# Filler matmuls on the TensorEngine in the waits around the normalisation sums

A Trainium2 kernel in raw Bass, reviewed for correctness before it was run.

## The reference

~~~python
import math
import jax, jax.numpy as jnp
from jax import lax
import numpy as np
D_MODEL = 1024
BATCH = 1
SEQ = 128
DEPTH = 2
DEC_BATCH = 1
DEC_SEQ = 256
PAST_LEN = 128
GRID_W = 64
EPS = 1e-6
N_MOD = 6
POOL_GROUPS = 4
POOL_WINDOWS = (2, 4, 8, 16)
POOL_DIM = D_MODEL // 2
POOL_GROUP_DIM = POOL_DIM // POOL_GROUPS
ATT_HEADS = 4
ATT_QK_DIM = 64
ATT_V_DIM = 2 * ATT_QK_DIM
ATT_QK_TOTAL = ATT_HEADS * 2 * ATT_QK_DIM
ATT_DIM = ATT_HEADS * ATT_V_DIM
ROPE_BASE = 10000.0
Q_BLOCK = 128
SSD_DIM = D_MODEL // 2
SSD_HEAD_DIM = 64
SSD_HEADS = SSD_DIM // SSD_HEAD_DIM
SSD_GROUPS = 2
SSD_STATE = 128
SSD_CONV_W = 3
SSD_CHUNK = 128
SSD_XBC_DIM = SSD_DIM + 2 * SSD_GROUPS * SSD_STATE
MIX_DIM = POOL_DIM + ATT_DIM + SSD_DIM
IN_SIZES = (POOL_DIM, ATT_QK_TOTAL, ATT_QK_TOTAL, ATT_DIM, SSD_DIM, SSD_XBC_DIM, 2 * SSD_HEADS)
IN_DIM = sum(IN_SIZES)
FFN_DIM = ((8 * D_MODEL // 3 + 127) // 128) * 128
FFN_CONV_W = 3
kernel_name = 'hybrid_flow_prefix_trunk'
def split_sizes(x, sizes, axis=-1):
    idx, acc = [], 0
    for s in sizes[:-1]:
        acc += s
        idx.append(acc)
    return jnp.split(x, idx, axis=axis)
def rmsnorm(x, g):
    xf = x.astype(jnp.float32)
    y = xf * lax.rsqrt(jnp.mean(xf * xf, axis=-1, keepdims=True) + EPS)
    return (y * g.astype(jnp.float32)).astype(x.dtype)
def dwconv_centred(x, w, b):
    k = w.shape[0]
    y = lax.conv_general_dilated(x, w[:, None, :].astype(x.dtype), window_strides=(1,),
                                 padding=[(k // 2, k // 2)],
                                 dimension_numbers=('NWC', 'WIO', 'NWC'),
                                 feature_group_count=x.shape[-1])
    return y + b.astype(x.dtype)
def multiscale_pool_mixer(u, pool_w, pool_scale):
    b, n, _ = u.shape
    uf = u.astype(jnp.float32).reshape(b, n, POOL_GROUPS, POOL_GROUP_DIM)
    cs = jnp.concatenate([jnp.zeros_like(uf[:, :1]), jnp.cumsum(uf, axis=1)], axis=1)
    half = jnp.array([w // 2 for w in POOL_WINDOWS], jnp.int32)
    t = jnp.arange(n, dtype=jnp.int32)[:, None]
    lo = jnp.clip(t - half, 0, n - 1)
    hi = jnp.clip(t + half - 1, 0, n - 1)
    g = jnp.arange(POOL_GROUPS, dtype=jnp.int32)[None, :]
    win_sum = cs[:, hi + 1, g, :] - cs[:, lo, g, :]
    count = (hi - lo + 1).astype(jnp.float32)[None, :, :, None]
    pooled = (win_sum / count - uf).astype(u.dtype)
    mixed = jnp.einsum('blgd,gde->blge', pooled, pool_w) * pool_scale.reshape(POOL_GROUPS, POOL_GROUP_DIM)
    return mixed.reshape(b, n, POOL_DIM)
def axial_rope_angles(n_tokens):
    rows = n_tokens // GRID_W
    row = jnp.repeat(jnp.arange(rows), GRID_W).astype(jnp.float32)
    col = jnp.tile(jnp.arange(GRID_W), rows).astype(jnp.float32)
    half = ATT_QK_DIM // 2
    inv = ROPE_BASE ** (-jnp.arange(0, half, 2, dtype=jnp.float32) / half)
    return row[:, None] * inv, col[:, None] * inv
def rope_rotate(x, ang):
    x1, x2 = jnp.split(x, 2, axis=-1)
    cos = jnp.cos(ang).astype(x.dtype)
    sin = jnp.sin(ang).astype(x.dtype)
    return jnp.concatenate([x1 * cos - x2 * sin, x2 * cos + x1 * sin], axis=-1)
def apply_axial_rope(x, ang_row, ang_col):
    half = ATT_QK_DIM // 2
    ar = ang_row[None, :, None, None, :]
    ac = ang_col[None, :, None, None, :]
    return jnp.concatenate([rope_rotate(x[..., :half], ar), rope_rotate(x[..., half:], ac)], axis=-1)
def diff_attention(q, k, v, lam):
    b, nq = q.shape[:2]
    nblk = nq // Q_BLOCK
    qb = jnp.moveaxis(q.reshape(b, nblk, Q_BLOCK, ATT_HEADS, 2, ATT_QK_DIM), 1, 0)
    scale = ATT_QK_DIM ** -0.5
    def block(qi):
        s = jnp.einsum('bqhmd,bkhmd->bhmqk', qi, k, preferred_element_type=jnp.float32) * scale
        p = jax.nn.softmax(s, axis=-1)
        a = p[:, :, 0] - lam * p[:, :, 1]
        return jnp.einsum('bhqk,bkhd->bqhd', a.astype(v.dtype), v)
    o = lax.map(block, qb)
    return jnp.moveaxis(o, 0, 1).reshape(b, nq, ATT_HEADS, ATT_V_DIM)
def segsum(a):
    q = a.shape[-1]
    x = jnp.broadcast_to(a[..., None], a.shape + (q,))
    x = jnp.where(jnp.tril(jnp.ones((q, q), bool), -1), x, 0.0)
    s = jnp.cumsum(x, axis=-2)
    return jnp.where(jnp.tril(jnp.ones((q, q), bool)), s, -jnp.inf)
def ssd_chunked_scan(x, dt, a, bm, cm, h0):
    b, n, h, pdim = x.shape
    nc, q = n // SSD_CHUNK, SSD_CHUNK
    xdt = (x.astype(jnp.float32) * dt[..., None]).reshape(b, nc, q, h, pdim)
    bc = bm.astype(jnp.float32).reshape(b, nc, q, h, SSD_STATE)
    cc = cm.astype(jnp.float32).reshape(b, nc, q, h, SSD_STATE)
    adt = (dt * a).reshape(b, nc, q, h).transpose(0, 3, 1, 2)
    a_cs = jnp.cumsum(adt, axis=-1)
    decay_in = jnp.exp(segsum(adt))
    y_diag = jnp.einsum('bclhn,bcshn,bhcls,bcshp->bclhp', cc, bc, decay_in, xdt)
    decay_to_end = jnp.exp(a_cs[..., -1:] - a_cs)
    chunk_states = jnp.einsum('bclhn,bhcl,bclhp->bchpn', bc, decay_to_end, xdt)
    chunk_decay = jnp.exp(a_cs[..., -1])
    def step(state, inp):
        st, dec = inp
        return state * dec[..., None, None] + st, state
    h_final, h_enter = lax.scan(step, h0.astype(jnp.float32),
                                (jnp.moveaxis(chunk_states, 1, 0), jnp.moveaxis(chunk_decay, 2, 0)))
    h_enter = jnp.moveaxis(h_enter, 0, 1)
    y_off = jnp.einsum('bclhn,bchpn,bhcl->bclhp', cc, h_enter, jnp.exp(a_cs))
    return (y_diag + y_off).reshape(b, n, h, pdim), h_final
def ssd_mixer(z, xbc, dt_raw, p, h0_f, h0_b):
    b, n, _ = xbc.shape
    xbc = jax.nn.silu(dwconv_centred(xbc, p['ssd_conv_w'], p['ssd_conv_b']))
    xs, bs, cs = split_sizes(xbc, (SSD_DIM, SSD_GROUPS * SSD_STATE, SSD_GROUPS * SSD_STATE))
    rep = SSD_HEADS // SSD_GROUPS
    x = xs.reshape(b, n, SSD_HEADS, SSD_HEAD_DIM)
    bm = jnp.repeat(bs.reshape(b, n, SSD_GROUPS, SSD_STATE), rep, axis=2)
    cm = jnp.repeat(cs.reshape(b, n, SSD_GROUPS, SSD_STATE), rep, axis=2)
    dt = jax.nn.softplus(dt_raw.astype(jnp.float32).reshape(b, n, 2, SSD_HEADS)
                         + p['ssd_dt_bias'].astype(jnp.float32))
    a = -jnp.exp(p['ssd_A_log'].astype(jnp.float32))
    y_f, h_f = ssd_chunked_scan(x, dt[:, :, 0], a[0], bm, cm, h0_f)
    flip = lambda t: jnp.flip(t, axis=1)
    y_b, h_b = ssd_chunked_scan(flip(x), flip(dt[:, :, 1]), a[1], flip(bm), flip(cm), h0_b)
    y = y_f + flip(y_b) + p['ssd_D'].astype(jnp.float32)[:, None] * x.astype(jnp.float32)
    yz = y.reshape(b, n, SSD_DIM) * jax.nn.silu(z.astype(jnp.float32))
    yz = yz.reshape(b, n, SSD_GROUPS, SSD_DIM // SSD_GROUPS)
    yz = yz * lax.rsqrt(jnp.mean(yz * yz, axis=-1, keepdims=True) + EPS)
    out = yz.reshape(b, n, SSD_DIM) * p['ssd_norm_g'].astype(jnp.float32)
    return out.astype(z.dtype), h_f, h_b
def trunk_layer(x, mod, p, lidx, rope_ang, ctx_kv, h0):
    b, n, _ = x.shape
    sh1, sc1, g1, sh2, sc2, g2 = jnp.split(mod[:, None, :].astype(x.dtype), N_MOD, axis=-1)
    h = rmsnorm(x, p['norm1_g']) * (1 + sc1) + sh1
    u, q, k, v, z, xbc, dt_raw = split_sizes(h @ p['w_in'], IN_SIZES)
    o_pool = multiscale_pool_mixer(u, p['pool_w'], p['pool_scale'])
    q = q.reshape(b, n, ATT_HEADS, 2, ATT_QK_DIM)
    k = k.reshape(b, n, ATT_HEADS, 2, ATT_QK_DIM)
    v = v.reshape(b, n, ATT_HEADS, ATT_V_DIM)
    if ctx_kv is None:
        k_keys, v_keys = k, v
    else:
        ang_r, ang_c = rope_ang
        q = apply_axial_rope(q, ang_r, ang_c)
        k_keys = jnp.concatenate([ctx_kv[0].astype(k.dtype), apply_axial_rope(k, ang_r, ang_c)], axis=1)
        v_keys = jnp.concatenate([ctx_kv[1].astype(v.dtype), v], axis=1)
    lam_init = 0.8 - 0.6 * math.exp(-0.3 * lidx)
    lp = p['att_lambda'].astype(jnp.float32)
    lam = jnp.exp(jnp.sum(lp[0] * lp[1])) - jnp.exp(jnp.sum(lp[2] * lp[3])) + lam_init
    o_att = diff_attention(q, k_keys, v_keys, lam)
    o_att = (rmsnorm(o_att, p['att_subln_g']) * (1 - lam_init)).reshape(b, n, ATT_DIM)
    o_ssd, h_f, h_b = ssd_mixer(z, xbc, dt_raw, p, h0[0], h0[1])
    gate_pool, gate_att, gate_ssd = jnp.split(jax.nn.sigmoid(h @ p['w_gate'] + p['b_gate']), 3, axis=-1)
    wb_pool, wb_att, wb_ssd = split_sizes(p['w_branch'], (POOL_DIM, ATT_DIM, SSD_DIM), axis=0)
    merged = gate_pool * (o_pool @ wb_pool) + gate_att * (o_att @ wb_att) + gate_ssd * (o_ssd @ wb_ssd)
    x = x + g1 * (merged @ p['w_out'])
    h2 = rmsnorm(x, p['norm2_g']) * (1 + sc2) + sh2
    up = dwconv_centred(h2 @ p['ffn_w_up'], p['ffn_conv_w'], p['ffn_conv_b'])
    a_gate, a_val = jnp.split(up, 2, axis=-1)
    x = x + g2 * ((jax.nn.silu(a_gate) * a_val) @ p['ffn_w_down'])
    return x, k, v, h_f, h_b
def setup_inputs(seed: int = 0) -> dict:
    key = jax.random.key(seed)
    keys = list(jax.random.split(key, 40))
    f32 = jnp.float32
    def nrm(shape, scale):
        return scale * jax.random.normal(keys.pop(), shape, f32)
    dt_init = jnp.exp(jax.random.uniform(keys.pop(), (DEPTH, 2, SSD_HEADS), f32,
                                         math.log(1e-3), math.log(1e-1)))
    a_init = jax.random.uniform(keys.pop(), (DEPTH, 2, SSD_HEADS), f32, 1.0, 16.0)
    return {
        'x_prompt': nrm((BATCH, SEQ, D_MODEL), 1.0),
        'x_sample': nrm((DEC_BATCH, DEC_SEQ, D_MODEL), 1.0),
        'c': nrm((DEC_BATCH, D_MODEL), 1.0),
        'cache_attn_k': nrm((DEC_BATCH, DEPTH, PAST_LEN, ATT_HEADS, 2, ATT_QK_DIM), 1.0),
        'cache_attn_v': nrm((DEC_BATCH, DEPTH, PAST_LEN, ATT_HEADS, ATT_V_DIM), 1.0),
        'state_ssd': nrm((DEC_BATCH, DEPTH, 2, SSD_HEADS, SSD_HEAD_DIM, SSD_STATE), 0.1),
        'c_ctx': nrm((D_MODEL,), 1.0),
        'w_mod': nrm((DEPTH, D_MODEL, N_MOD * D_MODEL), 0.5 * D_MODEL ** -0.5),
        'b_mod': nrm((DEPTH, N_MOD * D_MODEL), 0.02),
        'norm1_g': 1.0 + nrm((DEPTH, D_MODEL), 0.05),
        'w_in': nrm((DEPTH, D_MODEL, IN_DIM), D_MODEL ** -0.5),
        'pool_w': nrm((DEPTH, POOL_GROUPS, POOL_GROUP_DIM, POOL_GROUP_DIM), POOL_GROUP_DIM ** -0.5),
        'pool_scale': 1.0 + nrm((DEPTH, POOL_DIM), 0.1),
        'att_lambda': nrm((DEPTH, 4, ATT_QK_DIM), 0.1),
        'att_subln_g': 1.0 + nrm((DEPTH, ATT_V_DIM), 0.05),
        'ssd_conv_w': nrm((DEPTH, SSD_CONV_W, SSD_XBC_DIM), SSD_CONV_W ** -0.5),
        'ssd_conv_b': nrm((DEPTH, SSD_XBC_DIM), 0.02),
        'ssd_dt_bias': dt_init + jnp.log(-jnp.expm1(-dt_init)),
        'ssd_A_log': jnp.log(a_init),
        'ssd_D': 1.0 + nrm((DEPTH, SSD_HEADS), 0.1),
        'ssd_norm_g': 1.0 + nrm((DEPTH, SSD_DIM), 0.05),
        'w_gate': nrm((DEPTH, D_MODEL, 3 * D_MODEL), D_MODEL ** -0.5),
        'b_gate': nrm((DEPTH, 3 * D_MODEL), 0.02),
        'w_branch': nrm((DEPTH, MIX_DIM, D_MODEL), POOL_DIM ** -0.5),
        'w_out': nrm((DEPTH, D_MODEL, D_MODEL), D_MODEL ** -0.5),
        'norm2_g': 1.0 + nrm((DEPTH, D_MODEL), 0.05),
        'ffn_w_up': nrm((DEPTH, D_MODEL, 2 * FFN_DIM), D_MODEL ** -0.5),
        'ffn_conv_w': nrm((DEPTH, FFN_CONV_W, 2 * FFN_DIM), FFN_CONV_W ** -0.5),
        'ffn_conv_b': nrm((DEPTH, 2 * FFN_DIM), 0.02),
        'ffn_w_down': nrm((DEPTH, FFN_DIM, D_MODEL), FFN_DIM ** -0.5),
        'final_norm_g': 1.0 + nrm((D_MODEL,), 0.05),
    }
def reference(x_prompt, x_sample, c, cache_attn_k, cache_attn_v, state_ssd, c_ctx, w_mod, b_mod,
              norm1_g, w_in, pool_w, pool_scale, att_lambda, att_subln_g, ssd_conv_w, ssd_conv_b,
              ssd_dt_bias, ssd_A_log, ssd_D, ssd_norm_g, w_gate, b_gate, w_branch, w_out, norm2_g,
              ffn_w_up, ffn_conv_w, ffn_conv_b, ffn_w_down, final_norm_g):
    params = [dict(norm1_g=norm1_g[l], w_in=w_in[l], pool_w=pool_w[l], pool_scale=pool_scale[l],
                   att_lambda=att_lambda[l], att_subln_g=att_subln_g[l], ssd_conv_w=ssd_conv_w[l],
                   ssd_conv_b=ssd_conv_b[l], ssd_dt_bias=ssd_dt_bias[l], ssd_A_log=ssd_A_log[l],
                   ssd_D=ssd_D[l], ssd_norm_g=ssd_norm_g[l], w_gate=w_gate[l], b_gate=b_gate[l],
                   w_branch=w_branch[l], w_out=w_out[l], norm2_g=norm2_g[l], ffn_w_up=ffn_w_up[l],
                   ffn_conv_w=ffn_conv_w[l], ffn_conv_b=ffn_conv_b[l], ffn_w_down=ffn_w_down[l])
              for l in range(DEPTH)]
    xp = x_prompt
    h0_zero = jnp.zeros((x_prompt.shape[0], SSD_HEADS, SSD_HEAD_DIM, SSD_STATE), jnp.float32)
    new_k, new_v, new_s = [], [], []
    for l in range(DEPTH):
        mod_ctx = jax.nn.silu(c_ctx)[None, :] @ w_mod[l] + b_mod[l]
        xp, k_l, v_l, hf_l, hb_l = trunk_layer(xp, mod_ctx, params[l], l, None, None, (h0_zero, h0_zero))
        new_k.append(k_l)
        new_v.append(v_l)
        new_s.append(jnp.stack([hf_l, hb_l], axis=1))
    xs = x_sample
    rope_ang = axial_rope_angles(x_sample.shape[1])
    for l in range(DEPTH):
        mod_lat = jax.nn.silu(c) @ w_mod[l] + b_mod[l]
        xs = trunk_layer(xs, mod_lat, params[l], l, rope_ang,
                         (cache_attn_k[:, l], cache_attn_v[:, l]),
                         (state_ssd[:, l, 0], state_ssd[:, l, 1]))[0]
    y_prompt = rmsnorm(xp, final_norm_g)
    y_sample = rmsnorm(xs, final_norm_g)
    new_cache_attn_k = jnp.stack(new_k, axis=1)
    new_cache_attn_v = jnp.stack(new_v, axis=1)
    new_state_ssd = jnp.stack(new_s, axis=1)
    return (y_prompt, y_sample, new_cache_attn_k, new_cache_attn_v, new_state_ssd)
_drawn_inputs = setup_inputs
def setup_inputs(seed=0):
    import zlib
    import numpy as np
    out = dict(_drawn_inputs(seed))
    spreads = {}
    factors = {'pool_scale': 2.791,
     'att_lambda': 4.583,
     'att_subln_g': 6.529,
     'ssd_D': 5.996,
     'ssd_norm_g': 5.215,
     'b_gate': 8.0,
     'norm2_g': 2.805,
     'ffn_conv_b': 7.504}
    for name, (base, spread) in spreads.items():
        noise = np.random.default_rng([zlib.crc32(name.encode()), seed]).standard_normal(out[name].shape)
        drawn = base * np.exp(spread * noise) if base else spread * noise
        out[name] = __import__('jax').numpy.asarray(drawn.astype(out[name].dtype))
    for name, factor in factors.items():
        out[name] = (out[name] * factor).astype(out[name].dtype)
    return out
~~~

## The kernel before

This version passed the check below.

Parts that the change does not touch are left out, as marked.

~~~python
from contextlib import ExitStack
import numpy as np
import concourse.bass as bass
from concourse import mybir
F32 = mybir.dt.float32
F32R = mybir.dt.float32r
ALU = mybir.AluOpType
ACT = mybir.ActivationFunctionType
AX = mybir.AxisListType
P = 128
D = 1024
KT = D // P
DEPTH = 2
SEQ, LAT, PAST = 128, 256, 128
GRID_W = 64
EPS = 1e-6
CTX0 = LAT
T = CTX0 + SEQ
SEGS = ((0, LAT), (CTX0, T))
(A0, A1), (B0, B1) = SEGS
CHUNK0 = (0, P, CTX0)
NCH = 3
HEADS = 4
QK = 64
SCALE = QK ** -0.5
SSD_H, SSD_P, SSD_G = 8, 64, 2
WINDOWS = (2, 4, 8, 16)
PADL = 8
ULAT, UCTX = PADL, PADL + LAT + 2 * PADL
UW = UCTX + SEQ + PADL
FFN = ((8 * D // 3 + 127) // 128) * 128
FT = FFN // P
NEG = -1e30
TINY = 1e-37
XBC, UU, QQ, KK, VV, ZZ, GATE, BRANCH, OUT, UP, DOWN = (
    "xbc", "u", "q", "k", "v", "z", "gate", "branch", "out", "up", "down")
GROUPS = ([(XBC, j) for j in range(8)] + [(UU, j) for j in range(4)] + [(QQ, j) for j in range(4)]
# ... lines 38 to 40 left out
NG = len(GROUPS)
G_OF = {g: i for i, g in enumerate(GROUPS)}
BANKS = 4
LN_EXP = "natural_log_exp_and_others"
TANH_EXP = "exp_and_others"
DOWN_CUTS = ((0, 8), (8, 15), (15, FT))
UNITS = ([(XBC, j, 0) for j in range(8)] + [(UU, j, 0) for j in range(4)] + [(QQ, j, 0) for j in range(4)]
# ... lines 48 to 51 left out
NU = len(UNITS)
U_OF = {u: i for i, u in enumerate(UNITS)}
AHEAD = 3
NRAW, NMOD, NHL = 4, 2, 3
JOINT = 3
LEFT = (KT - 2) * P
POOLED_SQ = KT - 2
MODT = 6 * KT
MOD_HEAD = 2 * KT
MOD_G2 = 5 * KT
PE_SCALE = (2, 4)
DVE_AFFINE = (5, 7)
NWT = 2
UP0 = U_OF[(UP, 0, 0)]
DOWN0 = U_OF[(DOWN, 0, 0)]
PREP = DOWN0 + MOD_HEAD + 2
MIX0 = U_OF[(ZZ, 0, 0)]
UU0, BRANCH0, OUT0 = U_OF[(UU, 0, 0)], U_OF[(BRANCH, 0, 0)], U_OF[(OUT, 0, 0)]
ROWS_FFN = OUT0 + 2
POOL_LO = frozenset()
LO_NUMBER = {}
# ... lines 73 to 76 left out
FRONT = range(UU0, MIX0)
ROTATED = (U_OF[(QQ, 0, 0)], U_OF[(KK, 0, 0)])
EARLY = (3, 6)
LATE_ROWS = MIX0 + 9
LATE = range(LATE_ROWS, LATE_ROWS + 8)
LATE_DONE = LATE[-1]
LATE_TILE = 13
BEHIND = (JOINT, UP0 + JOINT, NU + JOINT, NU + UP0 + JOINT)
# ... lines 85 to 92 left out
def lo_number(n):
    return LO_NUMBER[n]
def done_after(u):
    kind, j, part = UNITS[u]
    if kind == VV:
        return [G_OF[(VV, c)] for c in range(NCH)] if part == 3 else []
    if kind == BRANCH:
        return [G_OF[(BRANCH, j)], G_OF[(BRANCH, j + 1)]]
    if kind == DOWN:
        return [G_OF[(DOWN, j)]] if part == 2 else []
    return [G_OF[(kind, j)]]
def head_slots(p):
    return [j for j in (2 * p, 2 * p + 1)] + [KT + j for j in (2 * p, 2 * p + 1) if j in PE_SCALE]
def mod_places():
    tiles = [(l, m) for l in range(DEPTH) for m in range(MODT)][MOD_HEAD:]
    units = []
    for l in range(DEPTH):
        units += [(l, u) for u in EARLY] + [(l, u) for u in FRONT if u not in ROTATED] + [(l, u) for u in LATE]
        units += [(l, UP0 + 5 * i + 7) for i in range(MODT - MOD_G2)]
        if l + 1 < DEPTH:
            units += [(l, DOWN0 + i) for i in range(MOD_HEAD + 2) if i not in (8, 17)]
    return dict(zip(units, tiles, strict=True))
MOD_PLACES = mod_places()
G2_LAST = [max(u for (_l, u), t in MOD_PLACES.items() if t == (lw, MODT - 1)) for lw in range(DEPTH)]
def mod_after(l, u):
    return MOD_PLACES.get((l, u))
MODS = [(l, u) for l in range(DEPTH) for u in range(NU) if mod_after(l, u)]
MOD_NO = {lu: i for i, lu in enumerate(MODS)}
MOD_LEAD = 4
def stream_order():
    order = []
    for n in range(DEPTH * NU + MOD_LEAD):
        if n < DEPTH * NU:
            order.append((n // NU, "w", n % NU))
        l, u = divmod(n - MOD_LEAD, NU)
        if n >= MOD_LEAD and (l, u) in MOD_NO:
            order.append((l, "mod", u))
    return order
STREAM = stream_order()
NS = len(STREAM)
COLS = {}
for _u, (_k, _j, _c) in enumerate(UNITS):
    COLS[_u] = P * (DOWN_CUTS[_c][1] - DOWN_CUTS[_c][0]) if _k == DOWN else P * KT
PAR = {}
_at = 0
for _name, _n in (("n2g", KT), ("pscale", 4), ("subg", 1), ("li", 1), ("oml", 1),
                  ("cw", 24), ("cb", 8), ("ssdg", 4), ("ssdD", 4), ("bgate", 24), ("fw", 6 * FT), ("fb", 2 * FT),
                  ("dtb", 16), ("alog", 16), ("lam", 4 * QK), ("wdt", KT * 16), ("plw", 4 * P)):
    PAR[_name] = (_at, _n)
    _at += _n
NPAR = _at
NBIAS = DEPTH * (MODT + KT)
TAB = {}
_at = 0
for _name, _n in (("ident", P), ("eps", 1), ("sel", 16), ("ones", P), ("le", P), ("ge", P), ("gt", P), ("lt", P),
                  ("negf", P), ("negb", P), ("cos", LAT), ("sin", LAT), ("edge", 64), ("heads", 12)):
    TAB[_name] = (_at, _n)
    _at += _n
NTAB = _at
TAB_FIRST = TAB["le"][0]
NATT = HEADS * NCH
NY = NCH * SSD_G
NMISC = 15
NCONV = 8 + 2 * FT
M_DT, M_DTT, M_SM, M_PW, M_ATT, M_SSD, M_N2 = 1, 2, 3, 4, 8, 12, 14
S_TASKS = ((0, 0), (1, 1), (2, 0), (2, 1))
ROTATE_SLOTS = (0, 1, 2, 3, 5, 6)
SLOT_PW, SLOT_X, SLOT_A, SLOT_S, SLOT_Y = 4, 14, 15, 17, 19
SLOT_BD = {4: (0, 1), 7: (2, 3)}
SLOT_WDC = 7
POOLING = (UU0 + 4, UU0 + 6, UU0 + 9, UU0 + 12)
Y_SLOTS = 2
SLOT_RMS = SLOT_Y + Y_SLOTS * NY + 1
Y_PAIRS = (KT - 2) // 2
Y_POOL = KT - 2
SLOT_SPLIT = U_OF[(GATE, 23, 0)] - MIX0
def scan_task(s, lag=0):
    y_, rest = divmod(s - lag - SLOT_Y, Y_SLOTS)
    return y_ if rest == 0 and 0 <= y_ < NY else None
def norm_number(l, nth):
    return 2 * l + nth - 1
def count(l, per, i):
    return l * per + i + 1
class Steps:
    def __init__(self, eng, sem):
        self.eng, self.sem, self.n = eng, sem, 0
    def then(self, ins):
        ins.then_inc(self.sem, 1)
        self.n += 1
        self.eng.wait_ge(self.sem, self.n)
def tables():
    t = np.zeros((P, NTAB), np.float32)
    def put(name, a):
        at, n = TAB[name]
        t[:, at:at + n] = a
    i, j = np.arange(P)[:, None], np.arange(P)[None, :]
    put("ident", i == j)
    put("ones", 1.0)
    put("le", i <= j)
    put("ge", i >= j)
    put("gt", i > j)
    put("lt", i < j)
    put("negf", np.where(j >= i, 0.0, NEG))
    put("negb", np.where(j <= i, 0.0, NEG))
    tok = np.arange(LAT)
    half = QK // 2
    inv = (np.float32(10000.0) ** (-np.arange(0, half, 2, dtype=np.float32) / np.float32(half))).astype(np.float32)
    ang = np.zeros((P, LAT), np.float32)
    sign = np.zeros((P, 1), np.float32)
    for p in range(P):
        d = p % QK
        pos = (tok // GRID_W if d < half else tok % GRID_W).astype(np.float32)
        ang[p] = pos * inv[d % (half // 2)]
        sign[p] = -1.0 if d % half < half // 2 else 1.0
    put("cos", np.cos(ang))
    put("sin", np.sin(ang) * sign)
    edge = np.zeros((4, 2, PADL), np.float32)
    for g, w in enumerate(WINDOWS):
        h = w // 2
        for k in range(PADL):
            edge[g, 0, k] = 1.0 / (min(k, h) + h)
            tail = PADL - k
            edge[g, 1, k] = 1.0 / (min(tail, h) + h)
    put("edge", edge.reshape(1, 64))
    put("eps", EPS)
    put("sel", np.arange(P)[:, None] % 16 == np.arange(16)[None, :])
    part, way, head = i // 16 % 2, i // 8 % 2, i % 8
    four = np.arange(4)[None, :]
    put("heads", np.concatenate([(part == 0) & (head % 4 == four), (part == 1) & (head % 4 == four),
                                 2 * (head // 4) + way == four], axis=1))
    return t
def build(nc, wstream, whead, par, bias, tab, xs, xp, cvec, cvec_rows, kc, vc, st0, fng, y, newk, newv, news):
    ctx = ExitStack()
    with ctx:
        def sb(name, shape, dt=F32, where=ctx):
            return where.enter_context(nc.sbuf_tensor(name, shape, dt))
        def sem(name):
            return ctx.enter_context(nc.semaphore(name))
        raw = sb("raw", [P, NRAW, P * KT])
        rawm = sb("rawm", [P, NMOD, P * KT])
        wh = sb("wh", [P, NHL, P * KT], F32R)
        wl = sb("wl", [P, NHL, P * KT], F32R)
        x = sb("x", [P, KT, T])
        hh = sb("hh", [P, KT, T], F32R)
        hl = sb("hl", [P, KT, T], F32R)
        with ExitStack() as a:
            gates = sb("gates", [P, 24, T], where=a)
            xbc = sb("xbc", [P, 8, T], where=a)
            zz = sb("zz", [P, 4, T], where=a)
            ut = sb("ut", [P, 4, UW], where=a)
            ot = sb("ot", [P, HEADS, T], where=a)
# ... lines 244 to 298 left out
        prm = sb("prm", [P, NPAR])
        tb = sb("tb", [P, NTAB])
        wd = sb("wd", [P, KT, 32], F32R)
        mod = sb("mod", [P, MODT, 2])
# ... lines 303 to 331 left out
        acc_all = ctx.enter_context(nc.psum_tensor("acc", [P, BANKS, 512], F32))
        acc = [acc_all[:, i, :] for i in range(BANKS)]
        rows_ps = acc_all[:, :, :].rearrange("p (v i) c -> p v (i c)", v=2)
        misc = ctx.enter_context(nc.psum_tensor("misc", [P, 512], F32))
        mix5 = ctx.enter_context(nc.psum_tensor("mix5", [P, 512], F32))
        mix6 = ctx.enter_context(nc.psum_tensor("mix6", [P, 512], F32))
        mix7 = ctx.enter_context(nc.psum_tensor("mix7", [P, 512], F32))
# ... lines 339 to 343 left out
        SUM_BANKS = (misc, mix5)
# ... lines 345 to 349 left out
        def tab_(name):
            at, n = TAB[name]
            return tb[:, at:at + n]
        ident, ones, le, ge, gt, lt = (tab_(n) for n in ("ident", "ones", "le", "ge", "gt", "lt"))
        tri, neg = (le, ge), (tab_("negf"), tab_("negb"))
        cos, sin = tab_("cos"), tab_("sin")
# ... lines 356 to 472 left out
        NSPLIT = SP_FF + FT
        F_N1, F_MG, F_N2, F_FF = 0, 8, 16, 24
        NFULL = F_FF + FT
# ... lines 476 to 507 left out
        def _(sp):
            sp.dma_start(cs[:, :], cvec).then_inc(cs_in, 16)
            sp.dma_start(bm[:, :], bias).then_inc(cs_in, 16)
            sp.dma_start(tb[:, 0:TAB_FIRST], tab[:, 0:TAB_FIRST]).then_inc(ones_in, 16)
            def load_head(j):
                sp.dma_start(head[:, 2 * j:2 * j + 2, :], whead[j].rearrange("p (a c) -> p a c", a=2)) \
# ... lines 514 to 518 left out
            for i, (l, kind, u) in enumerate(STREAM):
# ... lines 520 to 523 left out
                if i == JOINT + 1:
                    sp.dma_start(tb[:, TAB_FIRST:NTAB], tab[:, TAB_FIRST:NTAB]).then_inc(tab_in, 16)
                if kind == "w":
                    if l or u >= NRAW:
# ... lines 528 to 603 left out
            for l in range(DEPTH):
                if l:
                    pool.wait_ge(mod_used, sum(lu[0] < l for lu in MODS))
                else:
                    pool.wait_ge(h_lo, SP_N1 + KT)
                load_cache(l)
                for u in range(NU):
                    if u == OUT0:
                        pool.wait_ge(mod_used, sum(lu < (l, UP0) for lu in MODS))
                        pool.wait_ge(st_out, 32 * (l + 1))
                        pool.wait_ge(gb_done, count(l, 24, 23))
                        pool.dma_start(crow[:, :, :], cvec_rows).then_inc(crow_in, 16)
                    if u + AHEAD in POOL_LO:
                        lo(l, u + AHEAD)
                    if u == 4:
                        clear_pads(l)
                    if u in POOLING:
                        pooling(l, POOLING.index(u))
                    if u == MIX0 + 8:
                        pool.wait_ge(qk_done, count(l, 2 * HEADS, 2 * HEADS - 1))
                        pool.dma_start(newk[l], kt_[:, :, PAST + CTX0:PAST + T]).then_inc(k_out, 16)
                        pool.wait_ge(v_in, count(l, NCH, NCH - 1))
                        pool.dma_start(newv[l], vv[:, 3, :]).then_inc(v_out, 16)
                    if u == MIX0 + NATT + 2:
                        pool.wait_ge(av_done, count(l, NATT, NATT - 1))
                        pool.wait_ge(k_out, 16 * (l + 1))
                        pool.wait_ge(v_out, 16 * (l + 1))
                        for d in range(2):
                            pool.dma_start(hst[:, d, :], st0[l, d]).then_inc(state_in, 16)
                    if u in (MIX0 + SLOT_S + 2, MIX0 + SLOT_S + 3):
                        k = u - MIX0 - SLOT_S - 2
                        pool.wait_ge(st_done, count(l, 4, 2 + k))
                        pool.dma_start(news[l, k], end_state[k]).then_inc(st_out, 16)
                    if BRANCH0 + 5 <= u < BRANCH0 + 9:
                        for j in (2 * (u - BRANCH0 - 5), 2 * (u - BRANCH0 - 5) + 1):
                            pool.wait_ge(gb_done, count(l, 24, KT + j))
                            nc.gpsimd.tensor_tensor(gates[:, j, :], gates[:, j, :], gates[:, KT + j, :], ALU.add) \
                                .then_inc(mg_done, 1)
                    if u == LATE_ROWS - 2:
                        pool.wait_ge(qk_done, count(l, 2 * HEADS, 2 * HEADS - 1))
                        pool.wait_ge(op_done, count(l, 4, 3))
                        pool.dma_start(crow_late[:, :, :], cvec_rows).then_inc(crow_in, 16)
                    if OUT0 <= u < UP0:
                        if u == OUT0:
                            pool.wait_ge(misc_done, count(l, NMISC, 0))
                        sum_square(u - OUT0, norm_number(l, 1))
                    if u == DOWN0 + 2 and l + 1 < DEPTH:
                        pool.wait_ge(h_full, count(l, NFULL, NFULL - 1))
                        load_params(l + 1)
                    if u >= DOWN0 and UNITS[u][2] == 2:
                        if u == DOWN0 + 2:
                            pool.wait_ge(misc_done, count(l, NMISC, M_N2))
                        sum_square(UNITS[u][1], norm_number(l + 1, 0))
            pool.wait_ge(y_scaled, Y_POOL + 1)
            pool.wait_ge(rs_ready, 2 * DEPTH + 1)
            nc.gpsimd.tensor_tensor(yt[:, Y_POOL, :], yt[:, Y_POOL, :], rs[:, :], ALU.mult).then_inc(y_pooled, 1)
            pool.wait_ge(st_out, 32 * DEPTH)
            pool.wait_ge(k_out, 16 * DEPTH)
            pool.wait_ge(v_out, 16 * DEPTH)
        @block.tensor
        def _(pe):
            mm = nc.tensor.matmul
            def mean_squares(l, i):
                n = norm_number(l, i == M_N2)
                misc_turn(l, i)
                pe.wait_ge(sq_sum, POOLED_SQ * (n + 1))
                for (a0, a1), bank in zip(SEGS, SUM_BANKS):
                    mm(bank[:, a0:a1], ones, sqa[:, a0:a1], start=True, stop=False)
                pe.wait_ge(sq_done, KT + (KT - 1) * (n + 1))
                for (a0, a1), bank in zip(SEGS, SUM_BANKS):
                    mm(bank[:, a0:a1], ones, th[:, (KT - 2) % 2, a0:a1], start=False, stop=False)
                pe.wait_ge(sq_last, 2 * n + 1)
                mm(mz[:, A0:A1], ones, th[:, (KT - 1) % 2, A0:A1], start=False, stop=True).then_inc(sum_half, 1)
                pe.wait_ge(sq_last, 2 * n + 2)
                mm(mix5[:, B0:B1], ones, th[:, (KT - 1) % 2, B0:B1], start=False, stop=True).then_inc(misc_done, 1)
            def conditioning_rows():
                for v in range(2):
                    for k in range(KT):
                        last = mm(acc[2 * v + k // 4][:, P * (k % 4):P * (k % 4) + P],
                                  cpad[:, k, v:v + 1].to_broadcast([P, P]), ident, start=True, stop=True)
                    last.then_inc(rows_made, 1)
            def head_transposes(j):
                n = PE_SCALE.index(j)
                pe.wait_ge(head_in[j], 16)
                if n == 0:
                    pe.wait_ge(crow_ready, 2)
                    pe.wait_ge(rs_ready, 1)
                for half in range(2):
                    if n:
                        pe.wait_ge(wt_in, 2 * n + half - 1)
                    for i in range(4):
                        last = nc.tensor.transpose(wt_bank[half][:, P * i:P * i + P],
                                                   head[:, 2 * j + 1, P * (4 * half + i):P * (4 * half + i) + P], ident)
                    last.then_inc(wt_done, 1)
            def shift_products(j):
                p, i = divmod(j, 2)
                if p and i == 0:
                    pe.wait_ge(part_in, p)
                pe.wait_ge(head_in[j], 16)
                for k in range(KT):
                    g = k % 4
                    last = mm(mix6[32 * g:32 * g + 32, P * i:P * i + P], cpad[:, k, :], head[:, 2 * j, P * k:P * k + P],
                              start=(k < 4), stop=(k >= 4))
                return last
            def scale_products(j):
                p = j // 2
                n, at = PE_SCALE.index(j), P * head_slots(p).index(KT + j)
                for k in range(KT):
                    g = k % 4
                    if g == 0:
                        pe.wait_ge(wt_in, 2 * n + k // 4 + 1)
                    last = mm(mix6[32 * g:32 * g + 32, at:at + P], cpad[:, k, :], wt[:, n % NWT, k, :],
                              start=(k < 4), stop=(k >= 4))
                return last
            def head_sums(p):
                pe.wait_ge(part_in, p + 1)
                for i in range(len(head_slots(p))):
                    last = mm(head_bank[p][:, 2 * i:2 * i + 2], part[:, P * i:P * i + P], tab_("sel")[:, 0:2],
                              start=True, stop=True)
                last.then_inc(head_done, 1)
            def first_joint():
                def weights(i, k):
                    return wh[:, i, P * k:P * k + P], wl[:, i, P * k:P * k + P]
                def high_products(k, i):
                    w1, w2 = weights(i, k)
                    mm(acc[i][:, 0:T], w1, hh[:, k, :], start=(k == 0), stop=False)
                    mm(acc[i][:, 0:T], w2, hh[:, k, :], start=False, stop=False)
                def low_product(k, i):
                    return mm(acc[i][:, 0:T], weights(i, k)[0], hl[:, k, :], start=False, stop=(k == KT - 1))
                def tile(k):
                    if k == 0:
                        for i in range(JOINT):
                            wait_lo(pe, i)
                    pe.wait_ge(h_hi, count(0, NSPLIT, SP_N1 + k))
                    for i in range(JOINT):
                        high_products(k, i)
                    pe.wait_ge(h_lo, count(0, NSPLIT, SP_N1 + k))
                    for i in range(JOINT):
                        last = low_product(k, i)
                        if i == 0 and k == KT - 3:
                            last.then_inc(joint_left, 1)
                for p in range(1, KT // 2):
                    j = 2 * p
                    if j in PE_SCALE:
                        head_transposes(j)
                        shift_products(j)
                        if p > 1:
                            tile(j - 3)
                        scale_products(j)
                        shift_products(j + 1).then_inc(part_done, 1)
                    else:
# ... lines 755 to 842 left out
            def joint(l, u0, split0):
# ... lines 844 to 874 left out
                pe.wait_ge(h_lo, count(l, NSPLIT, split0 + KT - 1))
                mm(banks[0][:, 0:T], w1, hl[:, KT - 1, :], start=False, stop=True).then_inc(unit_used, 1)
                for i in range(1, JOINT):
                    product(i, KT - 2)
# ... lines 879 to 889 left out
            def time_transposes(l):
                misc_turn(l, M_DTT)
                for c in range(NCH):
                    last = mm(mz[:, 16 * c:16 * c + 16], dtc[0:32, CHUNK0[c]:CHUNK0[c] + P], tab_("sel")[0:32, :],
                              start=True, stop=True)
                last.then_inc(misc_done, 1)
            def cumulative(l):
# ... lines 897 to 900 left out
                for i, (m_, d) in enumerate(((le, 0), (ge, 1), (gt, 0), (lt, 1))):
                    mm(mz[:, n * i:n * i + n], m_, a3[:, :, SSD_H * d:SSD_H * d + SSD_H], start=True, stop=True)
                mm(mz[:, 4 * n:6 * n], ones, adt[:, :], start=True, stop=True)
                pe.wait_ge(ada_done, l + 1)
                for c in range(NCH):
# ... lines 906 to 908 left out
            def scores(l, i):
# ... lines 910 to 915 left out
                if i:
                    pe.wait_ge(exp_done, count(l, NATT, i - 1))
                for m_, bank in enumerate((mix5, mix6)):
                    q = slice(QK * m_, QK * m_ + QK)
                    last = mm(bank[:, 0:nk], qt[q, h, CHUNK0[t]:CHUNK0[t] + P], kt_[q, h, k0:k0 + nk],
                              start=True, stop=True)
                last.then_inc(s_done, 1)
            def transposes(l, i):
# ... lines 924 to 929 left out
                for b in range(n):
                    last = nc.tensor.transpose(mix7[:, P * b:P * b + P], pr[:, i % 2, 0, P * b:P * b + P], ident)
                last.then_inc(tr_done, 1)
            def values(l, i):
# ... lines 934 to 945 left out
            def chunk(l, c):
# ... lines 947 to 952 left out
                for j in range(4):
                    nc.tensor.transpose(mix5[:, P * j:P * j + P], xbc[:, j, tok], ident)
                for g in range(2):
                    nc.tensor.transpose(mix6[:, P * g:P * g + P], xbc[:, 4 + g, tok], ident)
                for g in range(2):
                    last = mm(mix6[:, P * (2 + g):P * (3 + g)], xbc[:, 4 + g, tok], xbc[:, 6 + g, tok],
                              start=True, stop=True)
                last.then_inc(xt_done, 1)
            def chunk_state(l, k):
# ... lines 962 to 967 left out
                for g in range(2):
                    last = mm(mix7[:, 2 * P * g:2 * P * g + 2 * P], bg[:, c, P * g:P * g + P],
                              xw[:, 2 * P * g:2 * P * g + 2 * P], start=True, stop=True)
                last.then_inc(cst_done, 1)
            def rows(l, y_):
                c, g = divmod(y_, 2)
                if y_:
                    pe.wait_ge(d_done, count(l, NY, y_ - 1))
                    pe.wait_ge(e_done, count(l, NY, y_ - 1))
                else:
                    pe.wait_ge(xt_in, count(l, NCH, NCH - 1))
                    pe.wait_ge(bd_done, count(l, 4, 3))
                for d, bank in enumerate((mix5, mix6)):
                    w = 2 * g + d
                    last = mm(bank[:, :], selr[32 * c:32 * c + 32, w:w + 1].to_broadcast([32, P]),
                              bd[32 * c:32 * c + 32, :, :].rearrange("p i t -> p (i t)"), start=True, stop=True)
                last.then_inc(bc_done, 1)
            def scan_out(l, y_):
                c, g = divmod(y_, 2)
                pe.wait_ge(m_done, count(l, NY, y_))
                if y_:
                    pe.wait_ge(yz_done, count(l, NY, y_ - 1))
                else:
                    pe.wait_ge(st_done, count(l, 4, 3))
                    pe.wait_ge(state_in, 32 * (l + 1))
                for i in range(4):
                    h = 4 * g + i
                    out = mix7[64 * (i % 2):64 * (i % 2) + 64, P * (i // 2):P * (i // 2) + P]
                    hs = slice(SSD_P * h, SSD_P * h + SSD_P)
                    ms = slice(P * i, P * i + P)
                    terms = [(xt[:, c, hs], ee[:, 0, ms])]
                    if c < 2:
                        terms += [(hst[:, (0, 3)[d] if c == 0 else (2, 1)[d], hs], eb[:, d, ms]) for d in range(2)]
                    for n, (s_, m_) in enumerate(terms):
                        last = mm(out, s_, m_, start=(n == 0), stop=(n == len(terms) - 1))
                last.then_inc(y_done, 1)
            def mixers(l, s):
                if 2 <= s < NATT + 2:
                    values(l, s - 2)
                if 1 <= s < NATT + 1:
                    transposes(l, s - 1)
                if s < NATT:
                    scores(l, s)
                if s == 0:
                    time_steps(l)
                if s == 1:
                    time_transposes(l)
                if s == 3:
                    cumulative(l)
                if SLOT_PW <= s < SLOT_PW + 4:
                    j = s - SLOT_PW
                    misc_turn(l, M_PW + j)
                    pe.wait_ge(pooled, count(l, 4, j))
                    mm(mz, prm_("plw", P * j, P), gates[:, 16 + j, :], start=True, stop=True).then_inc(misc_done, 1)
                if SLOT_X <= s < SLOT_X + NCH:
                    if s == SLOT_X:
                        pe.wait_ge(exp_done, count(l, NATT, NATT - 1))
                    chunk(l, s - SLOT_X)
                if SLOT_A <= s < SLOT_A + HEADS:
                    h = s - SLOT_A
                    misc_turn(l, M_ATT + h)
                    pe.wait_ge(osq_done, l + 1)
                    mm(mz, ones, rst[:, h, :], start=True, stop=True).then_inc(misc_done, 1)
                if SLOT_S <= s < SLOT_S + 4:
                    chunk_state(l, s - SLOT_S)
                if scan_task(s, Y_SLOTS) is not None:
                    scan_out(l, scan_task(s, Y_SLOTS))
                if scan_task(s) is not None:
                    rows(l, scan_task(s))
                if SLOT_RMS <= s < SLOT_RMS + 2:
                    g = s - SLOT_RMS
                    misc_turn(l, M_SSD + g)
                    pe.wait_ge(zsq_done, l + 1)
                    mm(mz, ones, rst[:, 2 * g, :], start=True, stop=False)
                    mm(mz, ones, rst[:, 2 * g + 1, :], start=False, stop=True).then_inc(misc_done, 1)
            pe.wait_ge(cs_ready, 1)
            pe.wait_ge(ones_in, 16)
            conditioning_rows()
            shift_products(0)
            first_squares()
            shift_products(1).then_inc(part_done, 1)
            head_sums(0)
            first_joint()
            for l in range(DEPTH):
                if l:
                    mean_squares(l, 0)
                for u in range(NU):
                    if u in (0, UP0):
                        if u:
                            mean_squares(l, M_N2)
                        if l or u:
                            joint(l, u, SP_N2 if u else SP_N1)
                    elif u not in (1, 2, UP0 + 1, UP0 + 2):
                        unit(l, u)
                    if MIX0 <= u <= MIX0 + SLOT_RMS + 1:
                        mixers(l, u - MIX0)
            mean_squares(DEPTH, 0)
        @block.scalar
        def _(act):
            af = nc.scalar.activation
            step = Steps(act, act_step)
            eps = tab_("eps")
            def hi(l, u):
                act.wait_ge(raw_in[raw_slot(u)], raw_value(l, u))
                if l * NU + u in BEHIND:
                    s = (l * NU + u) % NHL
                    act.wait_ge(joint_left, BEHIND.index(l * NU + u) + 1)
                    af(wh[:, s, 0:LEFT], raw[:, raw_slot(u), 0:LEFT], ACT.Copy).then_inc(hi_left, 1)
                    act.wait_ge(unit_used, l * NU + u - NHL + 1)
                    af(wh[:, s, LEFT:D], raw[:, raw_slot(u), LEFT:D], ACT.Copy).then_inc(hi_done, 1)
                    return
                if l * NU + u >= NHL:
                    act.wait_ge(unit_used, l * NU + u - NHL + 1)
                s, n = (l * NU + u) % NHL, COLS[u]
                af(wh[:, s, 0:n], raw[:, raw_slot(u), 0:n], ACT.Copy).then_inc(hi_done, 1)
            def inv_rms(l, i, n):
                if i == 0 and l == 0:
                    act.wait_ge(misc_done, count(l, NMISC, i))
                    step.then(af(rs[:, :], mz, ACT.Ln, bias=eps, scale=1.0 / n))
                    af(rs[:, :], rs[:, :], ACT.Exp, scale=-0.5).then_inc(rs_ready, 1)
                    return
                if i:
                    act.wait_ge(h_full, count(l, NFULL, F_N1 + KT - 1))
                else:
                    act.wait_ge(h_full, count(l - 1, NFULL, F_N2 + KT - 1))
                act.wait_ge(sum_half, norm_number(l, i == M_N2) + 1)
                step.then(af(rs[:, A0:A1], mz[:, A0:A1], ACT.Ln, bias=eps, scale=1.0 / n))
                af(rs[:, A0:A1], rs[:, A0:A1], ACT.Exp, scale=-0.5).then_inc(rs_half, 1)
                act.wait_ge(misc_done, count(l, NMISC, i))
                step.then(af(rs[:, B0:B1], mix5[:, B0:B1], ACT.Ln, bias=eps, scale=1.0 / n))
                af(rs[:, B0:B1], rs[:, B0:B1], ACT.Exp, scale=-0.5).then_inc(rs_ready, 1)
            def high(l, full, dst, src):
                if full is not None:
                    act.wait_ge(h_full, count(l, NFULL, full))
                af(dst, src, ACT.Copy).then_inc(h_hi, 1)
            def ahead(l, u):
                n = l * NU + u + AHEAD
                if n < DEPTH * NU:
                    hi(n // NU, n % NU)
            def affine(b, scale, shift0, j):
                for v, (a0, a1) in enumerate(SEGS):
                    last = af(b[:, a0:a1], b[:, a0:a1], ACT.Identity, bias=mod[:, shift0 + j, v:v + 1],
                              scale=scale[:, j, v:v + 1])
                step.then(last)
            def transposed(j):
                n = PE_SCALE.index(j)
                if n >= NWT:
                    act.wait_ge(part_done, PE_SCALE[n - NWT] // 2 + 1)
                for half in range(2):
                    act.wait_ge(wt_done, 2 * n + half + 1)
                    af(wt[:, n % NWT, 4 * half:4 * half + 4, :].rearrange("p k c -> p (k c)"), wt_bank[half],
                       ACT.Copy).then_inc(wt_in, 1)
            def head_part(p):
                act.wait_ge(part_done, p + 1)
                if p:
                    act.wait_ge(head_done, p)
                n = P * len(head_slots(p))
                af(part[:, 0:n], mix6[:, 0:n], ACT.Copy).then_inc(part_in, 1)
            def first_high(j):
                b = ring[j % 4]
                if j in DVE_AFFINE:
                    act.wait_ge(affine_done, DVE_AFFINE.index(j) + 1)
                else:
                    act.wait_ge(h_full, F_N1 + j + 1)
                    act.wait_ge(scale_ready, j // 2 + 1)
                    affine(b, sc1, 0, j)
# ... lines 1134 to 1241 left out
            def probabilities(l, i):
                nk = PAST + LAT if i % NCH < 2 else SEQ
                act.wait_ge(nm_done, count(l, NATT, i))
                if i >= 2:
                    act.wait_ge(tr_done, count(l, NATT, i - 2))
                    act.wait_ge(a_done, count(l, NATT, i - 2))
                for m_, bank in enumerate((mix5, mix6)):
                    last = af(pr[:, i % 2, m_, 0:nk], bank[:, 0:nk], ACT.Exp, bias=nmb[:, i % 2, m_:m_ + 1],
                              scale=SCALE, accum_out=rsm[:, i % 2, m_:m_ + 1])
                last.then_inc(exp_done, 1)
            def mixers(l, s):
# ... lines 1253 to 1285 left out
                if SLOT_X <= s < SLOT_X + NCH:
                    c = s - SLOT_X
                    act.wait_ge(xt_done, count(l, NCH, c))
                    af(xt[:, c, :], mix5[:, :], ACT.Copy)
                    af(bg[:, c, :], mix6[:, :], ACT.Copy).then_inc(xt_in, 1)
                if SLOT_A <= s < SLOT_A + HEADS:
                    h = s - SLOT_A
# ... lines 1293 to 1308 left out
                if scan_task(s) is not None:
# ... lines 1310 to 1312 left out
                    if y_ // 2 < 2:
                        if y_:
                            act.wait_ge(y_done, count(l, NY, y_ - 1))
                        for d, bank in enumerate((mix5, mix6)):
                            af(eb[:, d, :], bank[:, :], ACT.Exp)
                    af(ee[:, :, :], ee[:, :, :], ACT.Exp).then_inc(e_done, 1)
# ... lines 1319 to 1417 left out
        def _(dve):
# ... lines 1419 to 1634 left out
            def softmax_max(l, i):
                nk = PAST + LAT if i % NCH < 2 else SEQ
                dve.wait_ge(s_done, count(l, NATT, i))
                nc.vector.reduce_max(mxb[:, i % 2, 0:1], mix5[:, 0:nk], AX.X)
                step.then(nc.vector.reduce_max(mxb[:, i % 2, 1:2], mix6[:, 0:nk], AX.X))
                if i >= 2:
                    dve.wait_ge(exp_done, count(l, NATT, i - 2))
# ... lines 1642 to 1670 left out
            def decays(l, y_):
# ... lines 1672 to 1677 left out
                n = NCH * SSD_H
                for d, bank in enumerate((mix5, mix6)):
                    for i in range(4):
                        col = n * d + SSD_H * c + 4 * g + i
# ... lines 1682 to 1952 left out
def kernel(**inputs):
# ... lines 1954 to 2009 left out
    for name, a in ins.items():
        a = np.ascontiguousarray(a, dtype=np.float32)
        arrays[f"in_{name}_dram"] = a
        args.append(nc.dram_tensor(f"in_{name}_dram", a.shape, F32, kind="ExternalInput").ap())
    for name, shape in outs.items():
        args.append(nc.dram_tensor(f"out_{name}_dram", shape, F32, kind="ExternalOutput").ap())
# ... lines 2016 to 2023 left out
~~~

## The change

The TensorEngine idles while the inverse root mean square is formed and the first tiles of normalised activations are made, so its clock may drop before the dense products that follow. The change adds `fill_gap()`, which issues `GAP_PRODUCTS = 3` plain matmuls of the identity against the constant table into `mix6`, a bank meant to be free at those points. It is called once in the opening sequence, after `mean_squares(l, 0)` of the later layer, and after each `mean_squares(l, M_N2)`. The products are never read and carry no semaphore; they only keep the array busy.

~~~diff
--- before.py
+++ after.py
@@ -164,8 +164,9 @@
 Y_SLOTS = 2
 SLOT_RMS = SLOT_Y + Y_SLOTS * NY + 1
 Y_PAIRS = (KT - 2) // 2
 Y_POOL = KT - 2
+GAP_PRODUCTS = 3
 SLOT_SPLIT = U_OF[(GATE, 23, 0)] - MIX0
 def scan_task(s, lag=0):
     y_, rest = divmod(s - lag - SLOT_Y, Y_SLOTS)
     return y_ if rest == 0 and 0 <= y_ < NY else None
@@ -675,8 +676,11 @@
                 pe.wait_ge(sq_last, 2 * n + 1)
                 mm(mz[:, A0:A1], ones, th[:, (KT - 1) % 2, A0:A1], start=False, stop=True).then_inc(sum_half, 1)
                 pe.wait_ge(sq_last, 2 * n + 2)
                 mm(mix5[:, B0:B1], ones, th[:, (KT - 1) % 2, B0:B1], start=False, stop=True).then_inc(misc_done, 1)
+            def fill_gap():
+                for _ in range(GAP_PRODUCTS):
+                    mm(mix6[:, 0:T], ident, tb[:, 0:T], start=True, stop=True)
             def conditioning_rows():
                 for v in range(2):
                     for k in range(KT):
                         last = mm(acc[2 * v + k // 4][:, P * (k % 4):P * (k % 4) + P],
@@ -1043,19 +1047,22 @@
             pe.wait_ge(cs_ready, 1)
             pe.wait_ge(ones_in, 16)
             conditioning_rows()
             shift_products(0)
+            fill_gap()
             first_squares()
             shift_products(1).then_inc(part_done, 1)
             head_sums(0)
             first_joint()
             for l in range(DEPTH):
                 if l:
                     mean_squares(l, 0)
+                    fill_gap()
                 for u in range(NU):
                     if u in (0, UP0):
                         if u:
                             mean_squares(l, M_N2)
+                            fill_gap()
                         if l or u:
                             joint(l, u, SP_N2 if u else SP_N1)
                     elif u not in (1, 2, UP0 + 1, UP0 + 2):
                         unit(l, u)
~~~

## The check

The check is the build for the chip, then a run in the instruction-level simulator with its race detector on. The run must end, and the outputs must be finite and agree with the reference within bounds. The ways it can end:

A. it passes
B. a data race: two accesses to the same memory (SBUF, PSUM or DRAM) that nothing orders, a PSUM bank conflict among them
C. a semaphore race: a wait that different increments can meet, or an increment or clear that is not ordered with a wait and can change what the wait sees
D. deadlock or hang: instructions wait on each other for ever, whether the build finds the cycle, the simulator stops, or the run times out
E. NaN or inf turns up in an output or on the way
F. wrong values: finite, but they differ from the reference by more than the check allows
G. a read of memory that was never written or still holds another tile's data, or an access out of bounds
H. the build refuses the kernel: no space, an operand or instruction that the hardware rules do not allow, or a check of the builder such as low-precision accumulation
I. the chip stops the program with an error

## The review, before the run

**Least trusted: the opening call, between `shift_products(0)` and `first_squares()`.** Two separate things go wrong there.

**Source operand, `tb[:, 0:T]`.**
- T is 256 + 128 = 384.
- The table begins with ident 128, eps 1, sel 16 and ones 128, so `TAB_FIRST` = 273.
- The first DMA writes only `tb[:, 0:TAB_FIRST]` and signals `ones_in`. Columns 273 to 383 belong to `le` and come from `sp.dma_start(tb[:, TAB_FIRST:NTAB], ...)`, which signals `tab_in`.
- Before the opening fill, the PE has waited only for `cs_ready`, `ones_in` and `head_in[0]`. None of these covers `tab_in`.
- The table DMA is issued at stream position `JOINT + 1` = 4. That is behind the early loads and four weight tiles of 512 KiB, and before the guard for `u >= NRAW`.
- Visible code gives SP no reason to wait for the PE before issuing it. The PE reads 111 columns per partition that this DMA writes, with no order either way.
- Sharing a queue with the `head_in[0]` load does not help. The Trainium skill's DMA page says that sharing a queue or engine is no substitute for the wait on a DMA's completion semaphore.
- The DMA may not even have been issued when the fill runs, so the bytes may also still be unwritten NaN. NaN would reach only columns 273 to 383 of `mix6`. The head phase rewrites those columns before any copy takes them, so an output NaN is unlikely.

**Destination, `mix6[:, 0:T]`.**
- `shift_products(0)` has just left its four partial sums in `mix6[32g:32g+32, 0:128]`. `head_part(0)` copies them out only after `part_done`, which `shift_products(1)` raises.
- `head_slots(0)` is `[0, 1]`, so columns 0 to 255 are copied.
- Each filler has `start=True`, which overwrites all 128 partitions of columns 0 to 383. `shift_products(1)` rebuilds only columns 128 to 255.
- Columns 0 to 127 therefore hold the identity. `head_sums(0)` turns that into 1 where the column modulo 16 equals v and 0 elsewhere, in place of the first shift tile.
- These are finite wrong values for layer 0, well beyond rounding. They would fail the comparison even if the read were ordered.

**Later calls.**
- After `mean_squares(1, 0)` the scan of layer 0 has ended, and after both `M_N2` sums the scan of the same layer has ended. The last readers of `mix6` are DVE in `decays` and ACT in the `eb` exponentials.
- `scan_out` waits for `m_done`, and `rows` waits for `d_done` and `e_done`. The mean-square wait on later activations comes after these too. Safe.
- `le` has been used by `cumulative` before the first of these calls, so the table has landed. Safe.
- The next real write of `mix6` is `scores`, in PE program order and with `start=True`. Safe.
- `mean_squares` uses `misc` and `mix5`, not `mix6`. Safe.

**Counts.** `fill_gap` neither waits nor increments, so no semaphore total changes and no cycle appears.

**Shapes and dtypes.** Identity [128, 128] against [128, 384] fp32 gives 384 fp32 columns in one 2 KiB bank. Both operands are F32 and start at partition 0. This is a legal matmul.

**PSUM ownership.** At the opening call no other engine has `mix6` open, since ACT reads it only after `part_done`. There is no bank conflict.

**Order of failure.** The read hazard sits in the filler instruction itself. The lost shift tile shows only when outputs are compared. The race detector should report the unordered DMA write against the PE read first. If the simulator checks for unwritten bytes sooner, it is an uninitialised read instead.

Chances: A 2%, B 46%, C 1%, D 1%, E 12%, F 14%, G 22%, H 1%, I 1%.

Forecast: B.

## The result

The version read memory that it had not written, or went out of bounds.

~~~text
RuntimeError: Attempt to read data for sbuf tensor tb (id: 60) accessed memory that's partially uninitialized
~~~

## The repair

A later version passed the same check. Against the failing version:

~~~diff
--- before.py
+++ after.py
@@ -160,18 +160,19 @@
 SLOT_PW, SLOT_X, SLOT_A, SLOT_S, SLOT_Y = 4, 14, 15, 17, 19
 SLOT_BD = {4: (0, 1), 7: (2, 3)}
 SLOT_WDC = 7
 POOLING = (UU0 + 4, UU0 + 6, UU0 + 9, UU0 + 12)
 Y_SLOTS = 2
 SLOT_RMS = SLOT_Y + Y_SLOTS * NY + 1
 Y_PAIRS = (KT - 2) // 2
 Y_POOL = KT - 2
 GAP_PRODUCTS = 3
+GAP_WIDTH = 2 * P
 SLOT_SPLIT = U_OF[(GATE, 23, 0)] - MIX0
 def scan_task(s, lag=0):
     y_, rest = divmod(s - lag - SLOT_Y, Y_SLOTS)
     return y_ if rest == 0 and 0 <= y_ < NY else None
 def norm_number(l, nth):
     return 2 * l + nth - 1
 def count(l, per, i):
     return l * per + i + 1
 class Steps:
@@ -671,21 +672,21 @@
                 for (a0, a1), bank in zip(SEGS, SUM_BANKS):
                     mm(bank[:, a0:a1], ones, sqa[:, a0:a1], start=True, stop=False)
                 pe.wait_ge(sq_done, KT + (KT - 1) * (n + 1))
                 for (a0, a1), bank in zip(SEGS, SUM_BANKS):
                     mm(bank[:, a0:a1], ones, th[:, (KT - 2) % 2, a0:a1], start=False, stop=False)
                 pe.wait_ge(sq_last, 2 * n + 1)
                 mm(mz[:, A0:A1], ones, th[:, (KT - 1) % 2, A0:A1], start=False, stop=True).then_inc(sum_half, 1)
                 pe.wait_ge(sq_last, 2 * n + 2)
                 mm(mix5[:, B0:B1], ones, th[:, (KT - 1) % 2, B0:B1], start=False, stop=True).then_inc(misc_done, 1)
-            def fill_gap():
-                for _ in range(GAP_PRODUCTS):
-                    mm(mix6[:, 0:T], ident, tb[:, 0:T], start=True, stop=True)
+            def fill_gap(n, width):
+                for _ in range(n):
+                    mm(mix6[:, 0:width], ident, tb[:, 0:width], start=True, stop=True)
             def conditioning_rows():
                 for v in range(2):
                     for k in range(KT):
                         last = mm(acc[2 * v + k // 4][:, P * (k % 4):P * (k % 4) + P],
                                   cpad[:, k, v:v + 1].to_broadcast([P, P]), ident, start=True, stop=True)
                     last.then_inc(rows_made, 1)
             def head_transposes(j):
                 n = PE_SCALE.index(j)
                 pe.wait_ge(head_in[j], 16)
@@ -1042,32 +1043,33 @@
                     g = s - SLOT_RMS
                     misc_turn(l, M_SSD + g)
                     pe.wait_ge(zsq_done, l + 1)
                     mm(mz, ones, rst[:, 2 * g, :], start=True, stop=False)
                     mm(mz, ones, rst[:, 2 * g + 1, :], start=False, stop=True).then_inc(misc_done, 1)
             pe.wait_ge(cs_ready, 1)
             pe.wait_ge(ones_in, 16)
             conditioning_rows()
             shift_products(0)
-            fill_gap()
+            for _ in range(GAP_PRODUCTS + 2):
+                mm(mix5[:, 0:GAP_WIDTH], ident, tb[:, 0:GAP_WIDTH], start=True, stop=True)
             first_squares()
             shift_products(1).then_inc(part_done, 1)
             head_sums(0)
             first_joint()
             for l in range(DEPTH):
                 if l:
                     mean_squares(l, 0)
-                    fill_gap()
+                    fill_gap(GAP_PRODUCTS, T)
                 for u in range(NU):
                     if u in (0, UP0):
                         if u:
                             mean_squares(l, M_N2)
-                            fill_gap()
+                            fill_gap(GAP_PRODUCTS, T)
                         if l or u:
                             joint(l, u, SP_N2 if u else SP_N1)
                     elif u not in (1, 2, UP0 + 1, UP0 + 2):
                         unit(l, u)
                     if MIX0 <= u <= MIX0 + SLOT_RMS + 1:
                         mixers(l, u - MIX0)
             mean_squares(DEPTH, 0)
         @block.scalar
         def _(act):
~~~

## Which parts matter

Each of these was run through the same check:

- only the part of the repair at lines 169 to 169 (from `SLOT_SPLIT = U_OF[(GATE, 23, 0)] - MIX0`) of the failing version: read memory that it had not written, or went out of bounds, as before

## Why

**The fault.** `fill_gap()` reads `tb[:, 0:T]`, and `T` is 256 + 128 = 384. The table starts with ident (128), eps (1), sel (16) and ones (128), so `le` begins at column 273, which is `TAB_FIRST`.

The SP engine loads the table in two DMAs. `sp.dma_start(tb[:, 0:TAB_FIRST], tab[:, 0:TAB_FIRST]).then_inc(ones_in, 16)` is issued early. The rest follows under `if i == JOINT + 1:`, that is at stream index 4, and signals `tab_in`.

The opening code on the TensorEngine is `pe.wait_ge(cs_ready, 1)`, `pe.wait_ge(ones_in, 16)`, `conditioning_rows()`, `shift_products(0)`, `fill_gap()`. The only other wait on that path is `head_in[0]`, inside `shift_products`. Nothing on that path waits for `tab_in`.

The first filler product therefore covers 273 loaded columns and 111 columns (273 to 383) that the second DMA had not yet filled. That mixture fits "accessed memory that's partially uninitialized" for `tb`.

The message names no instruction, but the opening call is the only one that fits. The change adds reads of `tb` in `fill_gap` alone. The later calls come after `cumulative` of layer 0 has read all of `le` (columns 273 to 400) in a version that passed.

**What removes it.** At the opening the repair reads `tb[:, 0:GAP_WIDTH]`, with `GAP_WIDTH = 2 * P` = 256. Since 256 is below 273, every column read is covered by the existing wait on `ones_in`. This is a cure: the operand now lies inside what that semaphore guarantees. Waiting for `tab_in` before the old call would also order the read, at the price of a stall there (not run).

**What does not remove it.** The run of a single part, at line 169, failed as before. The added constant does nothing until the opening call uses it.

The new signature `fill_gap(n, width)` and the calls `fill_gap(GAP_PRODUCTS, T)` leave the later products exactly as they were. The later passing version still reads 384 columns there. `GAP_PRODUCTS + 2` only lengthens the filler.

**A second fault behind the first.** The repair also moves the opening products from `mix6` to `mix5`. This does not bear on the message, but the code shows a reason for it.

`shift_products(0)` has just left its partial sums in columns 0 to 127 of `mix6`, and `head_part(0)` copies columns 0 to 255 only after `shift_products(1)` raises `part_done`. That second call writes columns 128 to 255. A `start=True` filler in between replaces the first 128 columns with the identity.

A version that narrowed the read and stayed in `mix6` should therefore give wrong values (not run).

**Not settled.** No run separates the width from the bank. Nor do the runs show whether the race detector would also have objected to the unordered DMA write. `first_squares` is among the lines left out, so the passing run, not the visible code, shows that `mix5` is free at that point.

## On a chip

The unordered read itself would probably do little harm, by the visible code: whatever bytes it picked up reach only columns 273 to 383 of `mix6`, which later `start=True` products overwrite before any copy takes them. The same opening call would still do harm on a chip, because it overwrites the partial sums of `shift_products(0)` and so gives finite wrong values. This rests on the code; nothing shown was run on a chip.

## The review in hindsight

The review named the cause exactly, 111 columns of `tb` read under `ones_in`, which does not cover them, but chose B where the result is G. The step that went wrong is "The race detector should report the unordered DMA write against the PE read first."

That assumed which check speaks first, against the review's own finding that "the bytes may also still be unwritten NaN". If the bytes have no earlier writer and the read comes before the write, the read meets never-written memory at once.

The code supported that order. The second table DMA is issued after stream indices 0 to 3, each 128 × 1024 fp32 values, or 512 KiB. The filler waits for only `cs_ready`, `ones_in` and `head_in[0]`, which point to the small early loads and the first head tile, though what raises `cs_ready` is among the lines left out. The review gave G 22% on the same facts and should have ranked it above B.

It also found the overwritten partial sums in `mix6`, which the repair avoids by moving to `mix5`. It cleared the later calls, which the passing version keeps at full width.

## What to carry to other kernels

When dummy work is added to keep an engine busy, check its source operand and its destination as strictly as those of a real instruction: list which DMA writes each column, which semaphore the issuing engine has waited on by then, and what the destination still holds that a later instruction reads. In a tensor loaded in two pieces, a piece whose landing nothing has shown, directly or through another engine, must not be read, and a helper that is safe late in the kernel may not be safe in its opening. Where an unordered read probably runs before the first write of its bytes, expect this simulator to report an uninitialised read rather than a race, as it did here.
